# A change to a kernel

A Trainium2 kernel in Tile. Each change is traced through the code before it is run; then its result is given, and at the end why.

## The inputs

From the reference program:

~~~python
D_MODEL = 1024
BATCH = 1
SEQ = 512
DEPTH = 1
GRID_W = 64
HEAD_DIM = 64
N_Q_HEADS = 8
N_KV_HEADS = 2
GQA_GROUP = N_Q_HEADS // N_KV_HEADS
ATTN_W = N_Q_HEADS * HEAD_DIM
KV_W = N_KV_HEADS * HEAD_DIM
Q_BLOCK = 128
ROPE_THETA = 10000.0
SSD_HEAD_DIM = 64
SSD_HEADS = 8
SSD_W = SSD_HEADS * SSD_HEAD_DIM
SSD_GROUPS = 2
HEADS_PER_GROUP = SSD_HEADS // SSD_GROUPS
D_STATE = 64
D_CONV = 7
CONV_CH = SSD_W + 2 * SSD_GROUPS * D_STATE
CHUNK = 128
SPLIT_SIZES = (ATTN_W, KV_W, KV_W, SSD_W, CONV_CH, 2 * SSD_HEADS, 2 * D_MODEL)
IN_PROJ = sum(SPLIT_SIZES)
N_EXPERT_GROUPS = 4
EXPERTS_PER_GROUP = 4
N_EXPERTS = N_EXPERT_GROUPS * EXPERTS_PER_GROUP
TOP_K_IN_GROUP = 2
D_EXPERT = 512
EPS = 1e-6
kernel_name = "hybrid_gqa_ssd_hiermoe_block"
_drawn_inputs = setup_inputs
def setup_inputs(seed: int = 0) -> dict:
    key = jax.random.key(seed)
    ks = jax.random.split(key, 24)
    f32 = jnp.float32
    L = DEPTH
    def nrm(k, shape, fan_in):
        return jax.random.normal(k, shape, f32) * (fan_in ** -0.5)
    def gain(k, shape):
        return 1.0 + 0.02 * jax.random.normal(k, shape, f32)
    dt0 = jnp.exp(jax.random.uniform(ks[9], (L, 2, SSD_HEADS), f32, math.log(1e-3), math.log(1e-1)))
    dt_bias = dt0 + jnp.log(-jnp.expm1(-dt0))
    return {
        "x": jax.random.normal(ks[0], (BATCH, SEQ, D_MODEL), f32),
        "norm_mix_w": gain(ks[1], (L, D_MODEL)),
        "w_in": nrm(ks[2], (L, D_MODEL, IN_PROJ), D_MODEL),
        "b_gate": 0.02 * jax.random.normal(ks[3], (L, 2 * D_MODEL), f32),
        "q_norm_w": gain(ks[4], (L, HEAD_DIM)),
        "k_norm_w": gain(ks[5], (L, HEAD_DIM)),
        "w_attn_o": nrm(ks[6], (L, ATTN_W, D_MODEL), ATTN_W),
        "conv_w": nrm(ks[7], (L, D_CONV, CONV_CH), D_CONV),
        "conv_b": 0.02 * jax.random.normal(ks[8], (L, CONV_CH), f32),
        "dt_bias": dt_bias,
        "a_log": jnp.log(jax.random.uniform(ks[10], (L, 2, SSD_HEADS), f32, 1.0, 16.0)),
        "d_skip": 1.0 + 0.1 * jax.random.normal(ks[11], (L, SSD_HEADS), f32),
        "ssd_norm_w": gain(ks[12], (L, SSD_W)),
        "w_ssd_o": nrm(ks[13], (L, SSD_W, D_MODEL), SSD_W),
        "w_out": nrm(ks[14], (L, D_MODEL, D_MODEL), D_MODEL),
        "norm_ffn_w": gain(ks[15], (L, D_MODEL)),
        "w_router_group": nrm(ks[16], (L, D_MODEL, N_EXPERT_GROUPS), D_MODEL),
        "b_router_group": 0.01 * jax.random.normal(ks[17], (L, N_EXPERT_GROUPS), f32),
        "w_router_expert": nrm(ks[18], (L, D_MODEL, N_EXPERTS), D_MODEL),
        "b_router_expert": 0.01 * jax.random.normal(ks[19], (L, N_EXPERTS), f32),
        "w1": nrm(ks[20], (L, N_EXPERTS, D_MODEL, D_EXPERT), D_MODEL),
        "w3": nrm(ks[21], (L, N_EXPERTS, D_MODEL, D_EXPERT), D_MODEL),
        "w2": nrm(ks[22], (L, N_EXPERTS, D_EXPERT, D_MODEL), D_EXPERT),
    }
def setup_inputs(seed=0):
    import zlib
    import numpy as np
    out = dict(_drawn_inputs(seed))
    spreads = {}
    factors = {'b_gate': 4.849,
     'q_norm_w': 8.0,
     'k_norm_w': 8.0,
     'norm_ffn_w': 2.86,
     'b_router_group': 4.088,
     'b_router_expert': 8.0}
    for name, (base, spread) in spreads.items():
        noise = np.random.default_rng([zlib.crc32(name.encode()), seed]).standard_normal(out[name].shape)
        drawn = base * np.exp(spread * noise) if base else spread * noise
        out[name] = __import__('jax').numpy.asarray(drawn.astype(out[name].dtype))
    for name, factor in factors.items():
        out[name] = (out[name] * factor).astype(out[name].dtype)
    return out
~~~

## The kernel

This version passes the check below. Parts that the changes do not touch are left out, as marked.

~~~python
import math
from contextlib import ExitStack
import numpy as np
import concourse.bass as bass
import concourse.tile as tile
from concourse import mybir
from concourse._compat import with_exitstack
F32 = mybir.dt.float32
F32R = mybir.dt.float32r
BF16 = mybir.dt.bfloat16
I32 = mybir.dt.int32
AF = mybir.ActivationFunctionType
ALU = mybir.AluOpType
AX = mybir.AxisListType
PSUM = bass.MemoryType.PSUM
P = 128
S = 512
D = 1024
NT = S // P
KD = D // P
NH = 8
HD = 64
NE = 16
DE = 512
EPS = 1e-6
C_ID, C_TF, C_TB, C_TS, C_IO = 0, 128, 256, 384, 512
C_TOK = 640
C_TC = 644
C_COS = 652
C_SIN = C_COS + 256
C_N = C_SIN + 256
NB_RAW, NB_WHL = 3, 2
NA8, NA4, NA2 = 4, 8, 9
NE4, NE4B, NE4C = 16, 8, 1
NG, AHEAD = 3,2
HP = 100000
SK = (1, 2, 3, 4, 5, 6, 2)
SB = 3
ORD = "z0 z1 x4 x5 z2 x0 x1 z3 x2 x3"
P_A = (10, 3, 3, 2, 2, 2, 4, 2)
SPL = 2
F_C = 4
F_D = 4
F_E = 1.5
PSB = {"mm": 2, "sc": 3, "tp": 2, "ac": 1}
CAP, OVF = 96, 104
R_CW, R_CB, R_BG, R_SN, R_NF, R_N = 32, 74, 80, 96, 100, 108
def constants():
    c = np.zeros((P, C_N), np.float32)
    p = np.arange(P)
    c[:, C_ID:C_ID + P] = np.eye(P)
    c[:, C_TF:C_TF + P] = p[:, None] <= p[None, :]
    c[:, C_TB:C_TB + P] = p[:, None] >= p[None, :]
    c[:, C_TS:C_TS + P] = p[:, None] < p[None, :]
    c[:, C_IO:C_IO + P] = p[None, :]
    for t in range(NT):
        c[:, C_TOK + t] = t * P + p
        c[:, C_TC + 2 * t] = p
        c[:, C_TC + 2 * t + 1] = t * P
    tok = np.arange(S)
    half = HD // 2
    inv = (np.float32(10000.0) ** (-np.arange(0, half, 2, dtype=np.float32) / np.float32(half))).astype(np.float32)
    ang_r = (tok // 64).astype(np.float32)[:, None] * inv[None, :]
    ang_c = (tok % 64).astype(np.float32)[:, None] * inv[None, :]
    cos = np.concatenate([np.cos(ang_r)] * 2 + [np.cos(ang_c)] * 2, axis=1)
    sin = np.concatenate([-np.sin(ang_r), np.sin(ang_r), -np.sin(ang_c), np.sin(ang_c)], axis=1)
    c[:, C_COS:C_COS + 256] = cos.reshape(NT, P, HD).transpose(1, 0, 2).reshape(P, 256)
    c[:, C_SIN:C_SIN + 256] = sin.reshape(NT, P, HD).transpose(1, 0, 2).reshape(P, 256)
    return c
@with_exitstack
def tile_block(ctx: ExitStack, tc: tile.TileContext, x, norm_mix_w, w_in, b_gate, q_norm_w, k_norm_w,
               w_attn_o, conv_w, conv_b, dt_bias, a_log, d_skip, ssd_norm_w, w_ssd_o, w_out,
               norm_ffn_w, w_router_group, b_router_group, w_router_expert, b_router_expert,
               w1, w3, w2, consts, out):
    nc = tc.nc
    V, A, T, G = nc.vector, nc.scalar, nc.tensor, nc.gpsimd
    x, out = x[0], out[0]
    ctx.enter_context(tc.manual_schedule(engines={nc.sync.engine}))
    cp = ctx.enter_context(tc.tile_pool(name="cp", bufs=1))
    tiny = ctx.enter_context(tc.tile_pool(name="tiny", bufs=2))
    rawp = ctx.enter_context(tc.tile_pool(name="rawp", bufs=NB_RAW))
    whl = ctx.enter_context(tc.tile_pool(name="whl", bufs=NB_WHL))
    psp = ctx.enter_context(tc.tile_pool(name="psp", bufs=2, space=PSUM))
    h2_d = tc.dram_tile([S, D], F32, name="h2_d")
    at_d = tc.dram_tile([64, P], F32, name="at_d")
    tab_d = tc.dram_tile([NE, P, 2 * NT], F32, name="tab_d")
    def bank(tag, nm):
        return psp.tile([P, 512], F32, tag=tag, name=nm, bufs=PSB[tag])
    def pool(name, side=None):
        st = ExitStack()
        p = st.enter_context(tc.tile_pool(name=name, bufs=1, side=side, reuse_waits="tile"))
        return p, st
    def alloc(pl_, tag, kb, bufs):
        def f(nm, dt=F32, pat=None, **kw):
            t_ = pl_.tile([P, kb * 256], dt, tag=tag, name=nm, bufs=bufs)
            return t_.rearrange(pat, **kw) if pat else t_
        return f
    def rsqrt(y, v, n, nm, tmp=None):
        if tmp is None:
            t = tiny.tile([P, n], I32, tag="rq_t%d" % n, name=nm + "_t")
            a = tiny.tile([P, n], F32, tag="rq_a%d" % n, name=nm + "_a")
        else:
            t, a = tmp
        V.tensor_scalar(t, v.bitcast(I32), 1, None, op0=ALU.logical_shift_right)
        V.tensor_scalar(y.bitcast(I32), t, -1, 0x5F3759DF, op0=ALU.mult, op1=ALU.add)
        for _ in range(3):
            V.tensor_tensor(a, y, y, op=ALU.mult)
            V.scalar_tensor_tensor(a, a, -0.5, v, op0=ALU.mult, op1=ALU.mult)
            V.scalar_tensor_tensor(y, a, 1.5, y, op0=ALU.add, op1=ALU.mult)
    def split(hi, lo, src):
        A.activation(hi, src, AF.Copy)
        V.tensor_tensor(lo, src, hi.bitcast(F32), op=ALU.subtract)
    wpools, wcount = [whl], [0]
    r4 = alloc(rawp, "raw", 4, NB_RAW)
    def hl_pair(nm):
        wp = wpools[wcount[0] % len(wpools)]
        wcount[0] += 1
        return [wp.tile([P, 1024], F32R, tag=x_, name=nm + "_" + x_) for x_ in ("hi", "lo")]
    def wsplit(raw, k, n, nm, after=None):
        hi, lo = [t_[:, :k * n].rearrange("p (k n) -> p k n", k=k) for t_ in hl_pair(nm)]
        if after:
            with tc.issue_after(after[0].ins):
                A.activation(hi, raw, AF.Copy)
            with tc.issue_after(after[1].ins):
                V.tensor_tensor(lo, raw, hi.bitcast(F32), op=ALU.subtract)
        else:
            with tc.high_priority(HP):
                split(hi, lo, raw)
        return hi, lo
    def piece(k, n, nm, parts):
        raw = rawp.tile([P, 1024], F32, tag="raw", name=nm + "_r")[:, :k * n].rearrange("p (k n) -> p k n", k=k)
        for (a, b, s) in parts:
            nc.sync.dma_start(raw[:, :, a:b], s)
        return wsplit(raw, k, n, nm)
    def mm3(ps, lh, ll, rh, rl, first, last):
        T.matmul(ps, lhsT=lh, rhs=rh, start=first, stop=False)
        T.matmul(ps, lhsT=lh, rhs=rl, start=False, stop=False)
        T.matmul(ps, lhsT=ll, rhs=rh, start=False, stop=last)
# ... lines 139 to 146 left out
    def a2(nm, dt=F32, pat=None, **kw):
        t_ = ap1.tile([P, 520], dt, tag="a2", name=nm, bufs=NA2)[:, 0:512]
        return t_.rearrange(pat, **kw) if pat else t_
    b2, b4 = a2, a4
    xp2 = [a8("x%d" % i, F32, "p (t d) -> p t d", t=2) for i in range(2)]
# ... lines 152 to 156 left out
    def load_x(t):
        xt = xp2[t // 2][:, t % 2, :]
        nc.sync.dma_start(xt, x[t * P:(t + 1) * P, :])
        xts.append(xt)
    KV_K = (0, 3, 6, 8)
# ... lines 162 to 169 left out
    cst = cp.tile([P, C_COS], F32, name="cst")
# ... lines 171 to 175 left out
    identr = cp.tile([P, P], F32R, name="identr")
    ones = cp.tile([P, P], F32, name="ones")
    G.memset(ones, 1.0)
    rows = cp.tile([P, P], F32, name="rows")
    G.memset(rows, 0.0)
    pc = cp.tile([P, R_N], F32, name="pc")
    prm = cp.tile([P, 180], F32, name="prm")
    for a, b, s in ((0, 16, dt_bias), (16, 32, a_log), (32, 96, q_norm_w), (96, 160, k_norm_w),
                    (160, 164, b_router_group), (164, 180, b_router_expert)):
        s = s[0] if len(s.shape) == 2 else s[0].rearrange("a b -> (a b)")
        G.dma_start(prm[:, a:b], s.partition_broadcast(P))
    wr = cp.tile([P, KD, 20], F32, name="wr")
# ... lines 188 to 192 left out
    qkr = [qp.tile([P, 640], F32, tag="qk", name="qk%d" % t, bufs=4) for t in range(NT)]
    v_s = qp.tile([P, NT, 2, P], F32R, tag="v_s", name="v_s")
    dtr = cp.tile([P, NT, 16], F32, name="dtr")
    kvw, qw = [], []
    def tok_weights():
        for k0, k1, raw in zip(KV_K[:-1], KV_K[1:], kvraw):
            n = (k1 - k0) * 272
            pair = hl_pair("kv%d" % k0) if k1 < KD else [kvl[:, 0:n], kvl[:, n:2 * n]]
            pair = [t_[:, :n].rearrange("p (k n) -> p k n", n=272) for t_ in pair]
            split(pair[0], pair[1], raw)
            kvw.extend([(pair[0][:, k, :], pair[1][:, k, :]) for k in range(k1 - k0)])
        qw[:] = [[g8("qw%s%d" % (x_, i), F32R, "p (k n) -> p k n", k=4) for x_ in "hl"] for i in range(2)]
        for k0 in range(0, KD, 2):
            raw = r4("q_r%d" % k0, F32, "p (k n) -> p k n", k=2)
            nc.sync.dma_start(raw, w_in_v[:, k0:k0 + 2, 0:512])
            if k0 in (2, 6):
                load_x(2 if k0 == 2 else 3)
            kk = k0 % 4
            split(qw[k0 // 4][0][:, kk:kk + 2, :], qw[k0 // 4][1][:, kk:kk + 2, :], raw)
    def tok_proj(t):
        bk = bank("sc", "kv_b%d" % t)
        ts_ = slice(t * P, (t + 1) * P)
        for k in range(KD):
# ... lines 216 to 227 left out
    ss1 = cp.tile([P, NT], F32, name="ss1")
    rs1 = cp.tile([P, NT], F32, name="rs1")
    def norm1(t):
# ... lines 231 to 235 left out
        for kb in range(2):
            pt = bank("tp", "ptx%d_%d" % (t, kb))
            for j in range(4):
                T.transpose(pt[:, j * P:(j + 1) * P], xts[t][:, (kb * 4 + j) * P:(kb * 4 + j + 1) * P], ident)
            split(hTh[kb][:, :, t * P:(t + 1) * P], hTl[kb][:, :, t * P:(t + 1) * P],
                  pt.rearrange("p (k s) -> p k s", k=4))
        return a_, v_
    ssq = cp.tile([P, NT, 10], F32, name="ssq")
    rsq = cp.tile([P, NT, 10], F32, name="rsq")
    def qk_norm(t):
# ... lines 246 to 252 left out
        V.tensor_tensor(qv, qv, rsq[:, t, :].unsqueeze(2).to_broadcast([P, 10, HD]), op=ALU.mult)
        for j, (a, n) in enumerate(((0, 8), (8, 2))):
            src = qv[:, a:a + n, :].rearrange("p h (e b c) -> p h e b c", e=2, b=2)
            dst = t1.rearrange("p (h e b c) -> p h e b c", e=2, b=2, c=16)[:, a:a + n]
# ... lines 257 to 262 left out
        V.tensor_tensor(qkr[t], qkr[t], t1, op=ALU.add)
    _, v_h = norm1(0)
    with tc.issue_after(v_h.ins):
        tok_weights()
        wsw = cp.tile([P, 2, HD], F32, name="wsw")
        for j in range(2):
            w_ = prm[:, 32 + 64 * j:96 + 64 * j]
            for b in range(2):
                V.tensor_copy(wsw[:, j, :].rearrange("p (a b c) -> p a b c", a=2, b=2)[:, :, b, :],
                              w_.rearrange("p (a b c) -> p a b c", a=2, b=2)[:, :, 1 - b, :])
        cs_t = b4("cs_t")[:, 0:512]
        G.dma_start(cs_t, consts[:, C_COS:C_COS + 512])
        wc = b2("wc", F32, "p (j t d) -> p j t d", j=2, t=NT)
        ws = b2("ws", F32, "p (j t d) -> p j t d", j=2, t=NT)
        for j in range(2):
            w_ = prm[:, 32 + 64 * j:96 + 64 * j]
            sc = 1.0 / math.sqrt(HD) if j == 0 else 1.0
            for src, base, dst in ((w_, 0, wc), (wsw[:, j, :], 256, ws)):
                V.scalar_tensor_tensor(dst[:, j], cs_t[:, base:base + 256].rearrange("p (t d) -> p t d", t=NT), sc,
                                       src.unsqueeze(1).to_broadcast([P, NT, HD]), op0=ALU.mult, op1=ALU.mult)
    norm1(1)
    tok_proj(0)
    norm1(2)
    qk_norm(0)
    tok_proj(1)
    a_sq, v_h = norm1(3)
    qk_norm(1)
    tok_proj(2)
    qk_norm(2)
    tok_proj(3)
    qk_norm(3)
    dsk = cp.tile([4, 2], F32, name="dsk")
    nc.sync.dma_start(dsk, d_skip[0].rearrange("(m h) -> m h", h=2))
    nc.sync.dma_start(rows[R_CW:R_CW + 42, :], conv_w[0].rearrange("j (m p) -> (j m) p", p=P))
    nc.sync.dma_start(rows[R_CB:R_CB + 6, :], conv_b[0].rearrange("(m p) -> m p", p=P))
    nc.sync.dma_start(rows[R_BG:R_BG + 16, :], b_gate[0].rearrange("(m p) -> m p", p=P))
    nc.sync.dma_start(rows[R_NF:R_NF + 8, :], norm_ffn_w[0].rearrange("(m p) -> m p", p=P))
    nc.sync.dma_start(rows[R_SN:R_SN + 4, :], ssd_norm_w[0].rearrange("(m p) -> m p", p=P))
    V.tensor_copy(rows[0:4, :].rearrange("p (h q) -> p h q", h=2), dsk.unsqueeze(2).to_broadcast([4, 2, 64]))
    pst = bank("tp", "pst")
    T.transpose(pst[:, :P], rows, ident)
    after_h = ExitStack()
    after_h.enter_context(tc.issue_after(v_h.ins))
    V.tensor_copy(pc, pst[:, :R_N])
    V.tensor_copy(identr, ident)
    rc = cp.tile([P, NT, NE, 5], BF16, name="rc")
    V.tensor_copy(rc[:, :, :, 0:2],
                  cst[:, C_TC:C_TC + 8].rearrange("p (t j) -> p t j", j=2).unsqueeze(2).to_broadcast([P, NT, NE, 2]))
    tkd = cp.tile([P, NT], F32, name="tkd")
    V.tensor_scalar(tkd, cst[:, C_TOK:C_TOK + NT], float(1 - S), None, op0=ALU.add)
    onb = cp.tile([P, P], BF16, name="onb")
    tsb = cp.tile([P, P], BF16, name="tsb")
    V.memset(onb, 1.0)
    V.tensor_copy(tsb, cst[:, C_TS:C_TS + P])
    after_h.close()
    aexp = cp.tile([P, 16], F32, name="aexp")
    with tc.issue_after(a_sq.ins):
        A.activation(aexp, prm[:, 16:32], AF.Exp)
    order = ExitStack()
    order.enter_context(tc.manual_schedule(engines={T.engine, A.engine, V.engine}))
    xT = a8("xT", F32, K4, k=4)
    BC = a4("BC", F32, "p (k s) -> p k s", k=2)
    x_tok = a8("x_tok", F32, K4, k=4)
    B_tok = a2("B_tok", F32, "p (c n) -> p c n", c=NT)
    Cd = a4("Cd", F32, "p (g s) -> p g s", g=2)
    zs = g8("zs", F32, K4, k=4)
    gat = []
    def xc(m):
        return xT[:, m, :] if m < 4 else BC[:, m - 4, :]
    later, clock = [], [0.0, 0]
    def defer(n, f):
        later.append((clock[1] + n, f))
    def ev_x(m, bk):
        u_ = ap1.tile([P, 520], F32, tag="a2", name="up%d" % m, bufs=NA2)
        def head():
            V.memset(u_[:, 0:3], 0.0)
            V.memset(u_[:, S + 3:S + 6], 0.0)
            A.activation(u_[:, 3:S + 3], bk, AF.Copy)
            A.activation(xc(m), u_[:, 0:S], AF.Identity,
                         scale=pc[:, R_CW + m:R_CW + m + 1], bias=pc[:, R_CB + m:R_CB + m + 1])
        def taps(q0, q1):
            for q in range(q0, q1):
                i = R_CW + q * 6 + m
                V.scalar_tensor_tensor(xc(m), u_[:, q:q + S], pc[:, i:i + 1], xc(m), op0=ALU.mult, op1=ALU.add)
        defer(1, head)
        defer(3, lambda: taps(1, 4))
        defer(6, lambda: taps(4, 7))
        defer(10, lambda: A.activation(xc(m), xc(m), AF.Silu))
        def tok():
            pt = bank("tp", "pxt%d" % m)
            for c in range(NT):
                T.transpose(pt[:, c * P:(c + 1) * P], xc(m)[:, c * P:(c + 1) * P], ident)
            dst = B_tok if m == 4 else x_tok[:, :, m * P:(m + 1) * P]
            defer(1, lambda: A.activation(dst, pt.rearrange("p (c n) -> p c n", c=NT), AF.Copy))
        def cd():
            for g in range(2):
                for hf in range(2):
                    A.activation(Cd[hf * 64:(hf + 1) * 64, g, :], BC[g * 64:(g + 1) * 64, 1, :], AF.Copy)
        defer(12, cd if m == 5 else tok)
    def ev_z(m, bk):
        defer(1, lambda: A.activation(zs[:, m, :], bk, AF.Silu))
    def ev_g(m, bk):
        if m % 4 == 0:
            gat.append(g8("gat%d" % (m // 4), F32, K4, k=4))
        g_ = gat[m // 4]
        defer(1, lambda: A.activation(g_[:, m % 4, :], bk, AF.Identity, bias=pc[:, R_BG + m:R_BG + m + 1]))
    chunks = [(c_[0], int(c_[1:])) for c_ in ORD.split()]
    chunks += [("g", m) for m in range(16) if ("g", m) not in chunks]
    base = {"x": (1280, ev_x), "z": (768, ev_z), "g": (2064, ev_g)}
    craw, csplit = {}, {}
    def chunk_load(i):
        if i < len(chunks):
            kind, m = chunks[i]
            c0 = base[kind][0] + m * P
            craw[i] = r4("wc_r%d" % i, F32, "p (k n) -> p k n", k=KD)
            nc.sync.dma_start(craw[i], w_in_v[:, :, c0:c0 + P])
    def chunk_split(i):
        if i < len(chunks):
            hi, lo = [t_.rearrange("p (k n) -> p k n", k=KD) for t_ in hl_pair("wc%d" % i)]
            raw = craw.pop(i)
            csplit[i] = hi, lo
            A.activation(hi, raw, AF.Copy)
            defer(1, lambda: V.tensor_tensor(lo, raw, hi.bitcast(F32), op=ALU.subtract))
            defer(1, lambda: chunk_load(i + NB_RAW))
    def stream():
        for i, (kind, m) in enumerate(chunks):
            wh, wl = csplit.pop(i)
            bk = bank("mm", "%s_b%d" % (kind, m))
            for k in range(KD):
                mm3(bk, wh[:, k, :], wl[:, k, :], hTh[k // 4][:, k % 4, :], hTl[k // 4][:, k % 4, :],
                    k == 0, k == KD - 1)
                if k == SPL:
                    chunk_split(i + 1)
                if k == KD - 1:
                    base[kind][1](m, bk)
                yield
    units = stream()
    def tick():
        clock[1] += 1
        for r_ in sorted([r_ for r_ in later if r_[0] <= clock[1]], key=lambda r_: r_[0]):
            later.remove(r_)
            r_[1]()
    def fill(n):
        clock[0] += n
        while clock[0] >= 1:
            clock[0] -= 1
            next(units, None)
            tick()
    for i in range(NB_RAW):
        chunk_load(i)
    chunk_split(0)
    tick()
    fill(P_A[0])
    def pair_split(dst, src):
        A.activation(dst[:, :, 0, :], src, AF.Copy)
        V.tensor_tensor(dst[:, :, 1, :], src, dst[:, :, 0, :].bitcast(F32), op=ALU.subtract)
    def head_t(tiles, j, nm):
        pt = psp.tile([P, 512], F32R, tag="tp", name=nm)
        for t in range(NT):
            T.transpose(pt[:, t * P:(t + 1) * P], tiles[t][:, j, :, :].rearrange("p a d -> p (a d)"), identr)
        return pt.bitcast(F32)
    def t64(nm, f=NT * 16):
        return cp.tile([P, f], F32, name=nm)
    dt, da, An, wend, etot = [t64(n).rearrange("p (c d h) -> p c d h", c=NT, d=2)
                              for n in ("dt", "da", "An", "wend", "etot")]
    def fl(ap):
        return ap.rearrange("p c d h -> p (c d h)")
    dr2 = dtr.rearrange("p c d -> p (c d)")
    sf = a2("sf")
    u, r, s_, z_, pl = [sf[:, i * 64:(i + 1) * 64] for i in range(5)]
    V.scalar_tensor_tensor(u, dr2, -1.0, dr2, op0=ALU.mult, op1=ALU.min)
    A.activation(u, u, AF.Exp)
    fill(P_A[1])
    V.tensor_scalar(r, u, 2.0, None, op0=ALU.add)
    V.reciprocal(r, r)
    V.tensor_tensor(s_, u, r, op=ALU.mult)
    V.tensor_tensor(z_, s_, s_, op=ALU.mult)
    V.tensor_scalar(pl, z_, 1.0 / 17, None, op0=ALU.mult)
    for n in (15, 13, 11, 9, 7, 5, 3):
        V.scalar_tensor_tensor(pl, pl, 1.0 / n, z_, op0=ALU.add, op1=ALU.mult)
    V.scalar_tensor_tensor(pl, pl, 1.0, s_, op0=ALU.add, op1=ALU.mult)
    V.tensor_scalar(u, dr2, 0.0, None, op0=ALU.max)
    V.scalar_tensor_tensor(fl(dt), pl, 2.0, u, op0=ALU.mult, op1=ALU.add)
    V.scalar_tensor_tensor(da.rearrange("p c d h -> p c (d h)"), dt.rearrange("p c d h -> p c (d h)"), -1.0,
                           aexp.unsqueeze(1).to_broadcast([P, NT, 16]), op0=ALU.mult, op1=ALU.mult)
    fill(P_A[2])
    pa = bank("sc", "pa")
    T.matmul(pa[:, 0:32], lhsT=trif, rhs=da[:, :, 0, :], start=True, stop=True)
    T.matmul(pa[:, 32:64], lhsT=trib, rhs=da[:, :, 1, :], start=True, stop=True)
    T.matmul(pa[:, 64:128], lhsT=ones, rhs=fl(da), start=True, stop=True)
    fill(P_A[3])
    for d in range(2):
        V.tensor_copy(An[:, :, d, :], pa[:, d * 32:(d + 1) * 32].rearrange("p (c h) -> p c h", h=8))
    V.tensor_tensor(fl(wend), pa[:, 64:128], fl(An), op=ALU.subtract)
    A.activation(fl(etot), pa[:, 64:128], AF.Exp)
    A.activation(wend, wend, AF.Exp)
    fill(P_A[4])
    V.tensor_tensor(wend, wend, dt, op=ALU.mult)
    pat = bank("sc", "pat")
    T.transpose(pat[:64, :P], fl(An), ident)
    fill(P_A[5])
    at_s = cp.tile([64, P], F32, name="at_s")
    V.tensor_copy(at_s, pat[:64, :P])
    G.dma_start(at_d, at_s)
    ksh = b4("ksh", F32R, "p (g s) -> p g s", g=2)
    ksl = b4("ksl", F32R, "p (g s) -> p g s", g=2)
    kd = []
    for t in range(NT):
        k_ = b2("kd%d" % t, F32R, "p (g j a d) -> p g j a d", g=2, j=2, a=2)
        src = qkr[t][:, 512:640].rearrange("p (g d) -> p g d", g=2)
        for a_ in range(2):
            A.activation(k_[:, :, 0, a_, :], src, AF.Copy)
        for a_ in range(2):
            V.tensor_tensor(k_[:, :, 1, a_, :], src, k_[:, :, 0, 0, :].bitcast(F32), op=ALU.subtract)
        kd.append(k_.rearrange("p g j a d -> p (g j) a d"))
        fill(P_A[6])
    for g in range(2):
        for j_, dst in enumerate((ksh, ksl)):
            ph = head_t(kd, 2 * g + j_, "pk%d_%d" % (g, j_))
            fill(P_A[7])
            A.activation(dst[:, g, :], ph, AF.Copy)
    fill(8 * max(i for i, c_ in enumerate(chunks) if c_[0] == "x") + 22 - clock[1])
    St = a8("St", F32, K4, k=4)
    Sa = a8("Sa", F32, K4, k=4)
    xws = {}
    def state_in(c):
        xw = a4("xw%d" % c, F32, "p (d h q) -> p d h q", d=2, h=8)
        for d in range(2):
            V.tensor_tensor(xw[:, d], x_tok[:, c, :].rearrange("p (h q) -> p h q", q=64),
                            wend[:, c, d, :].unsqueeze(2).to_broadcast([P, 8, 64]), op=ALU.mult)
        xws[c] = xw
    def state(c):
        xw = xws.pop(c)
        for g in range(2):
            st = bank("sc", "st%d_%d" % (c, g))
            for d in range(2):
                T.matmul(st[d * 64:(d + 1) * 64, :256], lhsT=B_tok[:, c, g * 64:(g + 1) * 64],
                         rhs=xw[:, d, g * 4:g * 4 + 4, :].rearrange("p h q -> p (h q)"), start=True, stop=True)
            A.activation(St[:, c, g * 256:(g + 1) * 256], st[:, :256], AF.Copy)
    def carry(i):
        d, cur = i
        nxt = cur + 1 - 2 * d
        sl = slice(d * 64, d * 64 + 64)
        if cur == (0, 3)[d]:
            V.memset(Sa[sl, cur, :], 0.0)
            V.tensor_copy(Sa[sl, nxt, :], St[sl, cur, :])
        else:
            V.tensor_tensor(Sa[sl, nxt, :].rearrange("p (h q) -> p h q", q=64),
                            Sa[sl, cur, :].rearrange("p (h q) -> p h q", q=64),
                            etot[sl, cur, d, :].unsqueeze(2).to_broadcast([64, 8, 64]), op=ALU.mult)
            V.tensor_tensor(Sa[sl, nxt, :], Sa[sl, nxt, :], St[sl, cur, :], op=ALU.add)
    yT = g8("yT", F32, K4, k=4)
    ssd, pys = {}, {}
    def parts(u):
        c, g = divmod(u, 2)
        return c, g, "%d_%d" % (c, g), slice(c * P, (c + 1) * P)
    def ssd_load(u):
        c, g, un, cs = parts(u)
        Ab = a4("Ab" + un, F32, "p (d h i) -> p d h i", d=2, h=4)
        for d in range(2):
            r0 = c * 16 + d * 8 + g * 4
            G.dma_start(Ab[:, d].rearrange("p h i -> p (h i)"),
                        at_d[r0:r0 + 4, :].rearrange("r i -> (r i)").partition_broadcast(P))
        Eb = a2("Eb" + un)
        for d in range(2):
            r0 = c * 16 + d * 8 + g * 4
            G.dma_start(Eb[d * 64:(d + 1) * 64, :],
                        at_d[r0:r0 + 4, :].rearrange("r i -> (r i)").partition_broadcast(64))
        ssd[u] = Ab, Eb.rearrange("p (h i) -> p h i", h=4)
    def ssd_decay(u):
        c, g, un, cs = parts(u)
        gs_ = slice(g * 64, (g + 1) * 64)
        Ab, E2 = ssd[u]
        pcb = bank("sc", "pcb" + un)
        T.matmul(pcb[:, :P], lhsT=BC[gs_, 0, cs], rhs=BC[gs_, 1, cs], start=True, stop=True)
        seg = a4("seg" + un, F32, "p (d h i) -> p d h i", d=2, h=4)
        for d in range(2):
            for hh in range(4):
                A.activation(seg[:, d, hh, :], Ab[:, d, hh, :], AF.Relu,
                             bias=An[:, c, d, g * 4 + hh:g * 4 + hh + 1], scale=-1.0)
        A.activation(seg, seg, AF.Exp, scale=-1.0)
        A.activation(E2, E2, AF.Exp)
        ssd[u] = pcb, seg, E2
    def ssd_mix(u):
        c, g, un, cs = parts(u)
        pcb, seg, E2 = ssd[u]
        cbm = tiny.tile([P, 2, P], F32, tag="cbm", name="cbm" + un)
        V.tensor_tensor(cbm[:, 0, :], pcb[:, :P], trif, op=ALU.mult)
        V.tensor_tensor(cbm[:, 1, :], pcb[:, :P], trib, op=ALU.mult)
        for d in range(2):
            for hh in range(4):
                V.scalar_tensor_tensor(seg[:, d, hh, :], seg[:, d, hh, :],
                                       dt[:, c, d, g * 4 + hh:g * 4 + hh + 1], cbm[:, d, :],
                                       op0=ALU.mult, op1=ALU.mult)
        M = a2("M" + un, F32, "p (h i) -> p h i", h=4)
        V.tensor_tensor(M, seg[:, 0], seg[:, 1], op=ALU.add)
        V.tensor_tensor(E2, E2, Cd[:, g, cs].unsqueeze(1).to_broadcast([P, 4, P]), op=ALU.mult)
        ssd[u] = M, E2
    def ssd_out(u):
        c, g, un, cs = parts(u)
        if g == 0:
            pys[c] = bank("ac", "py%d" % c)
        py = pys[c]
        M, E2 = ssd.pop(u)
        for hh in range(4):
            h = g * 4 + hh
            o = py[(h % 2) * 64:(h % 2) * 64 + 64, (h // 2) * P:(h // 2 + 1) * P]
            T.matmul(o, lhsT=x_tok[:, c, h * 64:(h + 1) * 64], rhs=M[:, hh, :], start=True, stop=False)
            T.matmul(o, lhsT=Sa[:, c, h * 64:(h + 1) * 64], rhs=E2[:, hh, :], start=False, stop=True)
        if g == 1:
            defer(1, lambda: y_out(c))
    ps_ = bank("sc", "pssq")
    def y_out(c):
        cs = slice(c * P, (c + 1) * P)
        for m in range(4):
            V.scalar_tensor_tensor(yT[:, m, cs], xT[:, m, cs], pc[:, m:m + 1], pys[c][:, m * P:(m + 1) * P],
                                   op0=ALU.mult, op1=ALU.add)
        V.tensor_tensor(yT[:, :, cs], yT[:, :, cs], zs[:, :, cs], op=ALU.mult)
        defer(2, lambda: A.activation(zs[:, :, cs], yT[:, :, cs], AF.Square))
        defer(4, lambda: y_ss(c))
    def y_ss(t):
        for m in range(4):
            T.matmul(ps_[:, 2 * t:2 * t + 2], lhsT=zs[:, m, t * P:(t + 1) * P], rhs=ones[:, 0:2],
                     start=(m == 0), stop=(m == 3))
    def run(steps, n):
        for i in sorted(steps):
            for _, f, a in sorted(steps[i], key=lambda r_: r_[0]):
                f(a)
            fill(n(i))
    steps = {}
    def at(i, o, f, a):
        steps.setdefault(i, []).append((o, f, a))
    for c in range(NT):
        at(c, 3, state_in, c)
        at(c + 1, 0, state, c)
    for i, k in ((3, (0, 0)), (4, (0, 1)), (5, (0, 2)), (5, (1, 3)), (5, (1, 2)), (5, (1, 1))):
        at(i, 1, carry, k)
    for u in range(2 * NT):
        at(SB + u - 1, 4, ssd_load, u)
        at(SB + u, 6, ssd_decay, u)
        at(SB + u + 1, 5, ssd_mix, u)
        at(SB + u + 2, 2, ssd_out, u)
    run(steps, lambda i: F_C if i < SB else F_D)
    vy = cp.tile([P, NT], F32, name="vy")
    ry = cp.tile([P, NT], F32, name="ry")
    attT_h = a8("attT_h", F32R, K4, k=4)
    attT_l = a8("attT_l", F32R, K4, k=4)
    ssdT_h = a8("ssdT_h", F32R, K4, k=4)
    ssdT_l = a8("ssdT_l", F32R, K4, k=4)
    def y_norm():
        V.tensor_scalar(vy, ps_[:, 0:2 * NT].rearrange("p (t j) -> p t j", j=2)[:, :, 0], 1.0 / 512, EPS,
                        op0=ALU.mult, op1=ALU.add)
        rsqrt(ry, vy, NT, "rsy")
        defer(2, y_rr)
    def y_rr():
        rr = bank("sc", "prr")
        for t in range(NT):
            T.matmul(rr[:, t * P:(t + 1) * P], lhsT=ry[:, t:t + 1].to_broadcast([P, P]), rhs=ident,
                     start=True, stop=True)
        for m in range(4):
            defer(1 + 2 * m, lambda m=m: y_scale(m, rr))
    def y_scale(m, rr):
        V.tensor_tensor(yT[:, m, :], yT[:, m, :], rr, op=ALU.mult)
        sw = pc[:, R_SN + m:R_SN + m + 1]
        A.activation(ssdT_h[:, m, :], yT[:, m, :], AF.Copy, scale=sw)
        V.scalar_tensor_tensor(ssdT_l[:, m, :], yT[:, m, :], sw, ssdT_h[:, m, :].bitcast(F32),
                               op0=ALU.mult, op1=ALU.subtract)
    defer(7, y_norm)
    ar, qss, qd = None, {}, None
    def q_heads(h):
        nonlocal qd
        if h % 4 == 0:
            qd = []
            for i in range(2):
                q2_ = b4("qd%d_%d" % (h, i), F32R, "p (t h a d) -> p t h a d", t=2, h=4, a=2)
                for t in range(2):
                    pair_split(q2_[:, t], qkr[2 * i + t][:, h * HD:(h + 4) * HD].rearrange("p (h d) -> p h d", d=HD))
                    qd.append(q2_[:, t])
        qss[h] = b2("qs%d" % h, F32R)
        A.activation(qss[h], head_t(qd, h % 4, "pqt%d" % h), AF.Copy)
    prs, pts, pos, ars = {}, {}, {}, {}
    scs, sms = {}, {}
    def scores(u):
        h, qt = divmod(u, NT)
        kv = h // 4
        sc = scs[u] = bank("sc", "sc%d" % u)
        ql = qss[h][:, qt * P:(qt + 1) * P]
        T.matmul(sc, lhsT=ql, rhs=ksh[:, kv, :], start=True, stop=False)
        T.matmul(sc, lhsT=ql, rhs=ksl[:, kv, :], start=False, stop=True)
    def softmax(u):
        sc = scs.pop(u)
        nm = tiny.tile([P, 1], F32, tag="nm", name="nm%d" % u, bufs=4)
        V.tensor_reduce(nm, sc, axis=AX.X, op=ALU.max, negate=True)
        pr_ = prs[u] = b2("pr%d" % u)
        sm = sms[u] = tiny.tile([P, 1], F32, tag="sm", name="sm%d" % u, bufs=4)
        A.activation(pr_, sc, AF.Exp, bias=nm, accum_out=sm)
    def normalize(u):
        sm, pr_ = sms.pop(u), prs[u]
        V.reciprocal(sm, sm)
        V.tensor_scalar(pr_, pr_, sm, None, op0=ALU.mult)
    def probs_t(u):
        pr_ = prs.pop(u)
        pt = scs[u] = bank("tp", "ppt%d" % u)
        for kt in range(NT):
            T.transpose(pt[:, kt * P:(kt + 1) * P], pr_[:, kt * P:(kt + 1) * P], ident)
    def probs_split(u):
        if u % 2 == 0:
            pts[u // 2] = [b4("PT%s%d" % (x_, u // 2), F32R, "p (k q) -> p k q", k=NT) for x_ in "hl"]
        PTh, PTl = pts[u // 2]
        q2 = slice((u % 2) * P, (u % 2 + 1) * P)
        split(PTh[:, :, q2], PTl[:, :, q2], scs.pop(u).rearrange("p (k q) -> p k q", k=NT))
    def values(j):
        h, qh = divmod(j, 2)
        if qh == 0:
            pos[h] = bank("ac", "po%d" % h)
        PTh, PTl = pts.pop(j)
        o = pos[h][:, qh * 256:(qh + 1) * 256]
        for kt in range(NT):
            T.matmul(o, lhsT=v_s[:, kt, h // 4, :], rhs=PTh[:, kt, :], start=(kt == 0), stop=False)
            T.matmul(o, lhsT=v_s[:, kt, h // 4, :], rhs=PTl[:, kt, :], start=False, stop=(kt == NT - 1))
    def head_out(h):
        hb = (h % 2) * 64
        if h % 2 == 0:
            ars[0] = b2("ar%d" % h)
        ar = ars[0]
        tm = b2("tm%d" % h)[0:64, :]
        po = pos.pop(h)
        A.activation(tm, po[64:128, :], AF.Copy)
        V.tensor_tensor(ar[hb:hb + 64, :], po[0:64, :], tm, op=ALU.add)
        if h % 2 == 1:
            split(attT_h[:, h // 2, :], attT_l[:, h // 2, :], ar)
    steps = {}
    for u in range(NH * NT):
        at(u, 3, scores, u)
        at(u + SK[0], 6, softmax, u)
        at(u + SK[1], 4, normalize, u)
        at(u + SK[2], 2, probs_t, u)
        at(u + SK[3], 5, probs_split, u)
    for h in range(NH):
        at(h * NT - SK[6], 7, q_heads, h)
        for qh in range(2):
            at(h * NT + 2 * qh + 1 + SK[4], 1, values, 2 * h + qh)
        at(h * NT + 3 + SK[5], 0, head_out, h)
    run(steps, lambda i: F_E)
    fill(1000)
    for i in range(4):
        A.activation(gat[i], gat[i], AF.Sigmoid)
# ... lines 710 to 738 left out
    ep = ctx.enter_context(tc.tile_pool(name="ep", bufs=1, reuse_waits="tile"))
    e4 = alloc(ep, "e4", 4, NE4)
    whl2 = ctx.enter_context(tc.tile_pool(name="whl2", bufs=2, reuse_waits="tile"))
# ... lines 742 to 745 left out
    wr_h = cp.tile([P, KD, 20], F32R, name="wr_h")
    wr_l = cp.tile([P, KD, 20], F32R, name="wr_l")
    V.tensor_tensor(wr, wr, pc[:, R_NF:R_NF + KD].unsqueeze(2).to_broadcast([P, KD, 20]), op=ALU.mult)
    split(wr_h, wr_l, wr)
    mk = cp.tile([P, NT, NE], BF16, name="mk")
    cw = cp.tile([P, NT, NE], F32, name="cw")
    x2h = [lp.tile([P, 2, D], F32, tag="x2", name="x2_%d" % i, bufs=2) for i in range(2)]
# ... lines 753 to 758 left out
    def wout_piece(nh, kq):
        return piece(2, 512, "wt%d_%d" % (nh, kq), [(0, 512, wv[:, kq * 2:kq * 2 + 2, nh * 512:(nh + 1) * 512])])
    def wout_mm(bk, t, kq, w):
        for k in range(2):
            kk = kq * 2 + k
            ts_ = slice(t * P, (t + 1) * P)
            mm3(bk, mTh[kk // 4][:, kk % 4, ts_], mTl[kk // 4][:, kk % 4, ts_], w[0][:, k, :], w[1][:, k, :],
                kk == 0, kk == KD - 1)
    def x2_add(t, nh, bk):
        ns = slice(nh * 512, (nh + 1) * 512)
        xs = x2h[t // 2][:, t % 2, ns]
        V.tensor_tensor(xs, xs, bk, op=ALU.add)
        sqj = lp.tile([P, 512], F32, tag="sqj", name="sqj%d_%d" % (t, nh))
        A.activation(sqj, xs, AF.Square, accum_out=ssh[:, t, nh:nh + 1])
    lgb = {}
    def u_half(t, kb):
        uh = l2("uh%d_%d" % (t, kb), F32R, K4, k=4)
        ul = l2("ul%d_%d" % (t, kb), F32R, K4, k=4)
        pt = bank("tp", "ph2_%d_%d" % (t, kb))
        for j in range(4):
            T.transpose(pt[:, j * P:(j + 1) * P], x2h[t // 2][:, t % 2, (kb * 4 + j) * P:(kb * 4 + j + 1) * P], ident)
        split(uh, ul, pt.rearrange(K4, k=4))
        if kb == 0:
            lgb[t] = bank("sc", "plg%d" % t)
        pl_ = lgb[t]
        for k in range(4):
            kk = kb * 4 + k
            mm3(pl_[:20, :P], wr_h[:, kk, :], wr_l[:, kk, :], uh[:, k, :], ul[:, k, :], kk == 0, kk == KD - 1)
    def logits_t(t):
        lgT = lp.tile([20, P], F32, tag="lgT", name="lgT%d" % t)
        V.tensor_copy(lgT, lgb[t][:20, :P])
        T.transpose(plt_[:, t * 20:(t + 1) * 20], lgT, ident[:20, :20])
    plt_ = bank("ac", "plt")
    ssh = cp.tile([P, NT, 2], F32, name="ssh")
    ss2 = cp.tile([P, NT], F32, name="ss2")
    rs2 = cp.tile([P, NT], F32, name="rs2")
    def h2_out(t0, t1):
        tp_ = slice(t0, t1)
        V.reduce_sum(ss2[:, tp_], ssh[:, tp_, :], axis=AX.X)
        V.tensor_scalar(ss2[:, tp_], ss2[:, tp_], 1.0 / D, EPS, op0=ALU.mult, op1=ALU.add)
        rsqrt(rs2[:, tp_], ss2[:, tp_], t1 - t0, "rs2_%d" % t0)
        for t in range(t0, t1):
            V.scalar_tensor_tensor(us[t], x2h[t // 2][:, t % 2, :], rs2[:, t:t + 1], nfw, op0=ALU.mult, op1=ALU.mult)
            G.dma_start(h2_d[t * P:(t + 1) * P, :], us[t])
    def rt(nm, shape, dt_=F32):
        return lp.tile([P] + shape, dt_, tag="r_" + nm, name="r_" + nm)
    lg = rt("lg", [NT, 20])
    def lg_t(t):
        V.scalar_tensor_tensor(lg[:, t, :], plt_[:, t * 20:(t + 1) * 20], rs2[:, t:t + 1], prm[:, 160:180],
                               op0=ALU.mult, op1=ALU.add)
    tags = ("mm", "mm", "sc", "sc")
    pos = [bank(tags[t], "px0_%d" % t) for t in range(NT)]
    for kq in range(4):
# ... lines 812 to 836 left out
    def b4_(a):
        return a.unsqueeze(2).to_broadcast([P, n5, 4])
# ... lines 839 to 859 left out
    for t in range(NT):
        V.scalar_tensor_tensor(mk[:, t, :].rearrange("p (g k) -> p g k", g=4),
                               wnv[:, t, 4:20].rearrange("p (g k) -> p g k", g=4), 1.5,
                               go[:, t, :].unsqueeze(2).to_broadcast([P, 4, 4]), op0=ALU.is_gt, op1=ALU.mult)
    pp = bank("sc", "pp")
    for t in range(NT):
        o = pp[:, t * NE:(t + 1) * NE]
# ... lines 867 to 869 left out
    slot = cp.tile([P, NT, NE], F32, name="slot")
    V.scalar_tensor_tensor(slot, mk, -1.0, tkd.unsqueeze(2).to_broadcast([P, NT, NE]), op0=ALU.add, op1=ALU.mult)
    V.tensor_tensor(slot, slot, pp[:, 0:NT * NE].rearrange("p (t e) -> p t e", t=NT), op=ALU.add)
    oh0 = lp.tile([P, NT, CAP], F32, tag="oh0", name="oh0")
# ... lines 874 to 877 left out
    for kb in range(2):
        pt = bank("tp", "pg0_%d" % kb)
        for j in range(4):
            for t in range(NT):
                T.matmul(pt[:, j * P:j * P + CAP], lhsT=us[t][:, (kb * 4 + j) * P:(kb * 4 + j + 1) * P],
                         rhs=oh0[:, t, :], start=(t == 0), stop=(t == NT - 1))
        split(hh0[:, kb * 4:kb * 4 + 4, :], hl0[:, kb * 4:kb * 4 + 4, :], pt.rearrange(K4, k=4)[:, :, :CAP])
    df = rt("df", [NT, NE])
    wsum = rt("wsum", [NT])
# ... lines 887 to 897 left out
    V.tensor_copy(rc[:, :, :, 4], df)
    pcn = bank("sc", "pcn")
    for t in range(NT):
        T.matmul(pcn[:, 0:NE], lhsT=onb, rhs=mk[:, t, :], start=(t == 0), stop=(t == NT - 1))
    cnt = cp.tile([P, NE], F32, name="cnt")
# ... lines 903 to 908 left out
    def hilo(tag, bufs, k, nm, n):
        t_ = xp.tile([P, k, OVF], F32R, tag=tag, name=nm, bufs=bufs)
        return t_[:, :, :n]
    def slots(sl, rhs_cols, nm, n):
        pi = bank("tp", "pi" + nm)
        oh = xp.tile([P, NT, OVF], BF16, tag="oh", name="oh" + nm, bufs=2)
        V.tensor_tensor(oh[:, :, :n], iota[:, :n].unsqueeze(1).to_broadcast([P, NT, n]),
# ... lines 916 to 919 left out
        ix = tiny.tile([P, 1], I32, tag="ix", name="ix" + nm, bufs=6)
        V.tensor_scalar(ix[:n], pi[:n, 0:1], pi[:n, 1:2], None, op0=ALU.add)
        ti = tiny.tile([P, 1], F32, tag="ti", name="ti" + nm, bufs=6)
        V.reduce_sum(ti[:n], pi[:n, 2:5], axis=AX.X)
        return ix, ti[:n]
    def stage0(sl, rhs_cols, nm, n=CAP):
        with tc.high_priority(2 * HP):
            ix, c = slots(sl, rhs_cols, nm, n)
        if nm == "e0":
            return ix, c, None
        g = gb("g" + nm)
        G.indirect_dma_start(g[:n], None, h2_d, bass.IndirectOffsetOnAxis(ap=ix[:n, 0:1], axis=0))
        return ix, c, g
# ... lines 933 to 936 left out
    def epiece(src, k, n, nm, after=None):
        raw = raws[ecount[0]](nm + "_r", F32, "p (k n) -> p k n", k=k)
        ecount[0] += 1
        nc.sync.dma_start(raw, src)
        return wsplit(raw, k, n, nm, after)
    def tokens_in(st, nm, n=CAP):
        ix, c, g = st
        hh_ = hilo("hh", 4, KD, "hh" + nm, n)
        hl_ = hilo("hh", 4, KD, "hl" + nm, n)
        with tc.high_priority(2 * HP):
            for kb in range(2):
                pt = bank("tp", "pg%s_%d" % (nm, kb))
                for j in range(4):
                    T.transpose(pt[:, j * P:j * P + n], g[:n, (kb * 4 + j) * P:(kb * 4 + j + 1) * P], ident[:n, :n])
                split(hh_[:, kb * 4:kb * 4 + 4, :], hl_[:, kb * 4:kb * 4 + 4, :],
                      pt.rearrange("p (k s) -> p k s", k=4)[:, :, :n])
        return ix, c, hh_, hl_
    def up(st, w, nm, n=CAP, after=None):
        ix, c, hh_, hl_ = st
        p_ = bank("mm", "p" + nm)
        for q in range(4):
            wh, wl = epiece(w[:, q * 2:q * 2 + 2, :], 2, 512, "%s_%d" % (nm, q), after)
            for k in range(2):
                kk = q * 2 + k
                mm3(p_[:n], hh_[:, kk, :], hl_[:, kk, :], wh[:, k, :], wl[:, k, :], kk == 0, kk == KD - 1)
        return p_
    def gate(st, pu, pv, nm, n=CAP):
        sl = b2("sl" + nm)
        with tc.high_priority(2 * HP):
            A.activation(sl[:n], pu[:n], AF.Silu)
            V.tensor_tensor(sl[:n], sl[:n], pv[:n], op=ALU.mult)
        return st[0], st[1], sl
    def gated(st, nm, n=CAP):
        ix, c, sl = st
        gh = hilo("gh", 4, 4, "gh" + nm, n)
        gl = hilo("gh", 4, 4, "gl" + nm, n)
        with tc.high_priority(2 * HP):
            pt = bank("tp", "pq" + nm)
            for j in range(4):
                T.transpose(pt[:, j * P:j * P + n], sl[:n, j * P:(j + 1) * P], ident[:n, :n])
            split(gh, gl, pt.rearrange("p (k s) -> p k s", k=4)[:, :, :n])
        return ix, c, gh, gl
    def down(st, w2s, nm, n=CAP):
        ix, c, gh, gl = st
        py = [bank("sc", "y%d%s" % (nb, nm)) for nb in range(2)]
        for k in range(4):
            wh, wl = epiece(w2s[:, k:k + 1, :], 1, D, "w%s_%d" % (nm, k))
            for nb in range(2):
                ns = slice(nb * 512, (nb + 1) * 512)
                mm3(py[nb][:n], gh[:, k, :], gl[:, k, :], wh[:, 0, ns], wl[:, 0, ns], k == 0, k == 3)
        y = yb("ys" + nm)
        for nb in range(2):
            A.activation(y[:n, nb * 512:(nb + 1) * 512], py[nb][:n], AF.Copy, scale=c)
        G.indirect_dma_start(out, bass.IndirectOffsetOnAxis(ap=ix[:n, 0:1], axis=0), y[:n], None,
                             compute_op=ALU.add)
# ... lines 992 to 994 left out
    def do0(e):
        return stage0(slot[:, :, e], lambda t: rc[:, t, e, :], "e%d" % e)
# ... lines 997 to 999 left out
    for e in range(NE):
        en = "e%d" % e
        if e + AHEAD < NE:
            s0[e + AHEAD] = do0(e + AHEAD)
        pu = up(hx, w1v[e], "u" + en, after=early if e == 0 else None)
        if e > 0:
            gx = gated(sx, "e%d" % (e - 1))
# ... lines 1007 to 1013 left out
    nxi = cp.tile([P, NE + 1], I32, name="nxi")
    nxf = cp.tile([P, NE + 1], F32, name="nxf")
# ... lines 1016 to 1020 left out
    tab = cp.tile([P, NE, 2 * NT], F32, name="tab")
# ... lines 1022 to 1024 left out
    cur = cp.tile([P, 2 * NT], F32, name="cur")
    rcx = cp.tile([P, NT, 5], BF16, name="rcx")
    dfx = cp.tile([P, NT], F32, name="dfx")
# ... lines 1028 to 1050 left out
_INS = ["x", "norm_mix_w", "w_in", "b_gate", "q_norm_w", "k_norm_w", "w_attn_o", "conv_w", "conv_b",
        "dt_bias", "a_log", "d_skip", "ssd_norm_w", "w_ssd_o", "w_out", "norm_ffn_w",
        "w_router_group", "b_router_group", "w_router_expert", "b_router_expert", "w1", "w3", "w2"]
def kernel(**inputs):
# ... lines 1055 to 1060 left out
    for name, a in vals.items():
        arrays["in_%s_dram" % name] = a
        args.append(nc.dram_tensor("in_%s_dram" % name, a.shape, mybir.dt.from_np(a.dtype), kind="ExternalInput").ap())
    args.append(nc.dram_tensor("out_0_dram", (1, S, D), F32, kind="ExternalOutput").ap())
# ... lines 1065 to 1069 left out
~~~

## The check

Each version is built for the chip and then run in the instruction-level simulator with its race detector on. The run must end, and the outputs must be finite and agree with the reference within bounds. A version can fail by a data race, a semaphore race, a deadlock, NaN or inf, wrong values, a read of memory that it has not written, or a refusal by the build. The simulator fills memory that was never written with NaN and refuses most reads of bytes that still belong to an earlier tile. Tile gives a tile its slot at its first write; tiles of one tag take their slots in the order in which the code first writes them, while other ready work may be reordered; a deadlock over slots is found when the kernel is built. The race detector takes semaphore waits and drains, with what follows from them, as order. Queue order serves between TensorE's matmuls and transposes, except in the row-tile case below; on another engine it does not order a compute instruction's write after an earlier compute instruction's read, whatever the distance. It also counts as data races, when nothing orders them, two engines on one PSUM bank and 32-partition quadrant, reads included; two matmuls from different row tiles of one tiling mode into one bank and quadrant; and two Pool instructions in which different Q7 cores both read or both write the same 16 partitions, the cores being counted from each operand's start partition. A wait on an engine's compute instruction covers its earlier compute instructions. Most reads of SBUF or PSUM bytes last written under another tensor's name are refused, padding included.

## Change 1, to the kernel above

~~~diff
--- before.py
+++ after.py
@@ -34,10 +34,10 @@
 NE4, NE4B, NE4C = 16, 8, 1
 NG, AHEAD = 3,2
 HP = 100000
-SK = (1, 2, 3, 4, 5, 6, 2)
-SB = 3
+SK = (1, 2, 3, 4, 6, 7, 3)
+SB = 4
 ORD = "z0 z1 x4 x5 z2 x0 x1 z3 x2 x3"
-P_A = (10, 3, 3, 2, 2, 2, 4, 2)
+P_A = (4, 4, 12, 3, 2, 2, 3, 2)
 SPL = 2
 F_C = 4
 F_D = 4
@@ -358,7 +358,7 @@
             for g in range(2):
                 for hf in range(2):
                     A.activation(Cd[hf * 64:(hf + 1) * 64, g, :], BC[g * 64:(g + 1) * 64, 1, :], AF.Copy)
-        defer(12, cd if m == 5 else tok)
+        defer(14, cd if m == 5 else tok)
     def ev_z(m, bk):
         defer(1, lambda: A.activation(zs[:, m, :], bk, AF.Silu))
     def ev_g(m, bk):
@@ -417,7 +417,7 @@
         A.activation(dst[:, :, 0, :], src, AF.Copy)
         V.tensor_tensor(dst[:, :, 1, :], src, dst[:, :, 0, :].bitcast(F32), op=ALU.subtract)
     def head_t(tiles, j, nm):
-        pt = psp.tile([P, 512], F32R, tag="tp", name=nm)
+        pt = psp.tile([P, 512], F32R, tag="sc", name=nm, bufs=PSB["sc"])
         for t in range(NT):
             T.transpose(pt[:, t * P:(t + 1) * P], tiles[t][:, j, :, :].rearrange("p a d -> p (a d)"), identr)
         return pt.bitcast(F32)
@@ -481,7 +481,7 @@
             ph = head_t(kd, 2 * g + j_, "pk%d_%d" % (g, j_))
             fill(P_A[7])
             A.activation(dst[:, g, :], ph, AF.Copy)
-    fill(8 * max(i for i, c_ in enumerate(chunks) if c_[0] == "x") + 22 - clock[1])
+    fill(8 * max(i for i, c_ in enumerate(chunks) if c_[0] == "x") + 24 - clock[1])
     St = a8("St", F32, K4, k=4)
     Sa = a8("Sa", F32, K4, k=4)
     xws = {}
@@ -561,7 +561,7 @@
     def ssd_out(u):
         c, g, un, cs = parts(u)
         if g == 0:
-            pys[c] = bank("ac", "py%d" % c)
+            pys[c] = bank("tp", "py%d" % c)
         py = pys[c]
         M, E2 = ssd.pop(u)
         for hh in range(4):
~~~

### Trace

1. The hunks in order.
 - `SK`: values go from step 2j+6 to 2j+7, `head_out` offset 6 to 7, `q_heads` lead 2 to 3. `SB` 3 to 4: every SSD unit runs one step later. `P_A`: filler counts. These touch tags a2, a4, a8, g8 and banks sc, tp, ac.
 - `defer(14, ...)`: `tok`/`cd` run two ticks later (tp bank `pxt`, `x_tok`, `B_tok`, `Cd`).
 - `head_t`: `pk`/`pqt` move from tp (2) to sc (3).
 - The fill before `St`: target clock 94 becomes 96.
 - `ssd_out`: `py` moves from ac (1) to tp (2).

2. Does the projection phase finish before its results are read? One `tick()` precedes the fills, so unit n runs at clock n+1. Last x chunk x3 has index 9: `ev_x` runs in unit 79 at clock 80. Silu comes at 90, `tok` at 94, the copy to `x_tok` at 95. The P_A fills give 4+4+12+3+2+2+4·3+4·2 = 47, hence clock 48, and `8*9 + 24 - 48` = 48 more units reach 96. First trip x4 (index 2): `ev_x` at 24, Silu 34, `tok` 38, `B_tok` 39. For x5: `cd` at 46 after Silu at 42. Every `state_in` read follows clock 95. Closed.

3. a2 (9 slots) in this phase: `up` lives from +1 to +6 ticks and x chunks are at least 8 apart, so one. `sf` one, `kd0..3` four, `B_tok` one: 7. `wc` and `ws` are last used by `qk_norm(3)`, presumably in its left-out body, which is emitted earlier. The set is the same as before the change.

4. Bank sc with `pk`: `pa` is last read by `A.activation(fl(etot), pa[:, 64:128]...)`, `pat` by the `at_s` copy, both emitted before the first `pk`. Each `pk` is copied after two fill ticks, and the stream writes only mm and `pxt` in tp. `bufs=PSB["sc"]` agrees with `bank`, and an F32R tile of 2 KiB is one bank. The matmul writes and ScalarE reads keep their legal memory.

5. The SSD run, by hand. The order within a step is state 0, carry 1, out 2, state_in 3, load 4, mix 5, decay 6. Step 3: state(2), carry(0,0), state_in(3), load(0). Step 4: state(3), carry(0,1), load(1), decay(0). Step 5: carries (0,2),(1,3),(1,2),(1,1), load(2), mix(0), decay(1). Step 6: out(0). Are all `Sa` parts written by then? Forward memsets index 0 and fills 1, 2, 3; backward memsets 3 and fills 2, 1, 0. Yes. The last, out(7), is step 13.

6. `py` in tp: `ssd_out(2c)` at step 6+2c writes it, `ssd_out(2c+1)` at the next step defers `y_out(c)` by one tick, inside that step's 4-tick fill. `py(c+1)` is written one step later. One is live. The last `pxt` was copied at clock 95. Each output region's start/stop pair completes before the next start, so cleared written-bits cost nothing; the Trainium skill, in its PSUM page, says that `first_mm` clears bits, not data. The `py` matmuls all contract over 128 partitions, so they bring no second row tile.

7. sc in the SSD run: `st` is evacuated by the following activation; `pcb(u)` is read by mix(u) at order 5 before decay(u+1) at order 6; `ps_` is first written by `y_ss(0)`. At most two are held. `pcb` uses row tile 0 or 64 by g, but reuse of a bank waits for its V or A readers, which waited for the matmul.

8. a4 (8 slots) in SSD: `BC`, `Cd`, `ksh`, `ksl` are 4. Step 4: `xw3` is freed at order 0, then `Ab0`, `Ab1`, `seg0`: 7. Middle steps: two `Ab` and one `seg`, again 7. The old version at step 3 held `xw3`, `Ab0`, `Ab1`, `seg0` plus 4 = 8. a2: three `Eb`, one `M`, at most `B_tok`: 5.

9. a4 in attention. `probs_split(2j)` allocates the PT pair at step 2j+4, order 5. `values(j)` now pops it at 2j+7, order 1. At 2j+6 pairs j and j+1 coexist: 4 tiles, against 2 before. Does this overflow? `ksh`, `ksl` 2, `qd` 2, PT 4: exactly 8. At 2j+8 pair j was consumed at 2j+7. `BC` ended with decay(7), `Cd` with mix(7), both emitted before attention. `q_heads(4)` at step 13 writes a new `qd` pair; the old pair's last reader is `q_heads(3)` at step 9, and at 13 only PT pair 4 is live. No writer waits on a later reader. Closed with no spare slot.

10. sc in attention. Step s: `scores(s)` order 3 beside unread `sc(s-1)`; softmax(s-1) order 6; `q_heads` order 7. With `ps_` or `prr` as a third: at order 3 the count is 3, at order 7 it is `sc(s)`, `pqt`, third = 3. `pqt` is copied at once, so `scores(s+1)` finds room. Can `ps_` and `prr` add to four? `y_norm` reads `ps_` last and `y_rr` comes two ticks later, so they do not overlap.

11. tp in attention: `ppt(s-3)` at order 2 beside `ppt(s-4)` until order 5, two of two; `pqt` no longer takes part. ac: `po(h)` is written from 4h+7 to 4h+9, read by `head_out(h)` at 4h+10, and the next starts at 4h+11. One slot suffices. The last `head_out(7)` is step 38.

12. Negative steps: `q_heads(0)` is at -3, `sorted` takes it first, and `qss[0]` exists for `scores(0)`. `qs` lives from 4h-3 to 4h+3: two; `pr` two, `ar` and `tm` two: 6 of 9 in a2.

13. Timing against the deferred y work. Clock at step 13 is 96+52 = 148: `y_out(3)` 149, Square 151, `y_ss(3)` 153. The run ends at 152, so `y_norm` is 159, `y_rr` 161, `y_scale` 162 to 168. All four a8 tiles (`xT`, `x_tok`, `St`, `Sa`) have had their last reader emitted before `ssdT_h` at 162; `attT_h` is first written near 177.

14. g8's slot count is left out. Could the shift reverse a release against a write? `gat2` (chunk 18) is written at tick 153, the same tick as `y_ss(3)`, the last reader of `zs`. `y_ss` was put in `later` at clock 149 and the gate activation at 152; the stable sort emits `y_ss` first. `gat3` at 185 follows `yT`'s last use at 168. `gat1` (121) now precedes `yT` (125), but nothing is released between them. So every earlier release still precedes the write that could need it.

15. Forecast. No fault found. The riskiest new access is the write of a second PT pair into tag a4 with all 8 slots taken; `at(h * NT + 2 * qh + 1 + SK[4], 1, values, 2 * h + qh)` releases the older pair at 2j+7, before the next split at 2j+8. Values and operands are otherwise unchanged, so the version should pass.

Verdict before the run: it passes the check (chance of passing: 90 in 100).

### Result

The version passed the check.

## Why change 1 passed

A near version read memory that it had not written, or went out of bounds:

~~~text
RuntimeError: Attempt to read data for sbuf tensor x_tok_652 (id: 82) accessed memory that's potentially conflicting with
  - nx_91 (line 95, id: 8)
~~~

From that version to this one:

~~~diff
--- before.py
+++ after.py
@@ -482,5 +482,5 @@
             fill(P_A[7])
             A.activation(dst[:, g, :], ph, AF.Copy)
-    fill(8 * max(i for i, c_ in enumerate(chunks) if c_[0] == "x") + 22 - clock[1])
+    fill(8 * max(i for i, c_ in enumerate(chunks) if c_[0] == "x") + 24 - clock[1])
     St = a8("St", F32, K4, k=4)
     Sa = a8("Sa", F32, K4, k=4)
~~~

The tightest place is the gap between the last `x_tok` write and its first read. Chunk `x3` has index 9, so its last unit is 79 and `ev_x` runs at clock 80. `defer(14, cd if m == 5 else tok)` puts `tok` at 94, and its inner `defer(1, ...)` emits the copy into `x_tok[:, :, m * P:(m + 1) * P]` at 95. `state_in(0)` then reads the whole of `x_tok[:, c, :]` before any further fill.

The `P_A` fills bring the clock to 48, and `fill(8 * max(...) + 24 - clock[1])` runs it to 96, one tick past the copy.

The near version keeps the delay of 14 but fills only to 94. `tok` has then run and its copy has not, so the columns of `m` = 3 are read before their write. Its message names `x_tok` over bytes of `nx`, an earlier tile in that memory. It does not name the reader; `state_in(0)` is the likely one.

The rule comes from the code and the message: Tile orders a read only after writes already emitted, and the check refuses most reads of bytes last written under another name. In the older kernel `defer(12, ...)` put the copy at 93, before its fill to 94.

On a chip. No chip run of this version is shown, and a pass in the simulator leaves that open.

The trace in hindsight. The forecast was right. Step 2 decided it: Silu at 90, `tok` at 94, copy at 95, clock 96 before `state_in`. One number is off: step 13 puts the first write of `attT_h` near 177, but the run visits only steps that have entries, and -2 and -1 have none. Fifteen steps of 1.5 come before `head_out(1)` at step 14, so that write is at clock 174, still after the last readers of the four a8 tiles. The last step ranked the second PT pair in tag a4 as riskiest, while the near run shows the `x_tok` margin of one tick to be at least as tight. The result settles for this build the doubts over the full a4 tag (8 of 8), three sc banks in attention, and `py` sharing tp. Step 3 rested on the left-out body of `qk_norm`, and step 14 on the unprinted slot count of g8.

To carry over. When a deferred producer is delayed in a hand-clocked kernel, add up its full chain, inner defers included, and check that the fill before the first consumer passes the tick of the last write.
